# A change to a kernel

A Trainium2 kernel in Tile. Each change is traced through the code before it is run; then its result is given, and at the end why.

## The inputs

From the reference program:

~~~python
D_MODEL = 1024
BATCH = 1
SEQ = 1024
DEPTH = 1
DEC_BATCH = 1
DEC_SEQ = 256
PAST_LEN = 128
GRID_W = 64
N_HEADS = 8
HEAD_DIM = 64
ATTN_WIDTH = N_HEADS * HEAD_DIM
CONV_WIDTH = D_MODEL - ATTN_WIDTH
WIN_H_MAX = 8
WIN_W = 16
Q_COL_BLOCK = 16
K_COL_BLOCK = Q_COL_BLOCK + WIN_W
D_FF = 2816
PROJ_WIDTH = 3 * ATTN_WIDTH + 3 * CONV_WIDTH + 2 * D_MODEL
DEEPNORM_ALPHA = (2 * DEPTH) ** 0.25
DEEPNORM_BETA = (8 * DEPTH) ** -0.25
LN_EPS = 1e-5
kernel_name = 'hybrid_natten_shortconv_deepnorm_encoder'
_first_inputs = setup_inputs
_narrow_inputs = setup_inputs
~~~

The reference program's inputs, by name, type and shape:

~~~text
x_prompt: float32 [1, 1024, 1024]
x_sample: float32 [1, 256, 1024]
w_in: float32 [1, 1024, 5120]
b_in: float32 [1, 5120]
attn_rpb: float32 [1, 8, 15, 31]
sc_conv_w: float32 [1, 3, 512]
sc_conv_b: float32 [1, 512]
w_br_attn: float32 [1, 512, 1024]
w_br_conv: float32 [1, 512, 1024]
w_o: float32 [1, 1024, 1024]
b_o: float32 [1, 1024]
ln1_g: float32 [1, 1024]
ln1_b: float32 [1, 1024]
ffn_w_up: float32 [1, 1024, 5632]
ffn_b_up: float32 [1, 5632]
ffn_conv_w: float32 [1, 3, 5632]
ffn_conv_b: float32 [1, 5632]
ffn_w_down: float32 [1, 2816, 1024]
ffn_b_down: float32 [1, 1024]
ln2_g: float32 [1, 1024]
ln2_b: float32 [1, 1024]
~~~

## The kernel

This version passes the check below. Parts that the changes do not touch are left out, as marked.

~~~python
import math
from contextlib import ExitStack
import concourse.bass as bass
import concourse.tile as tile
from concourse import mybir
from concourse._compat import with_exitstack
from concourse.masks import make_identity
F32 = mybir.dt.float32
F32R = mybir.dt.float32r
BF16 = mybir.dt.bfloat16
AF = mybir.ActivationFunctionType
ALU = mybir.AluOpType
PSUM = bass.MemoryType.PSUM
DRAM = bass.MemoryType.DRAM
P = 128
D = 1024
NK = D // P
SEQS = (1024, 256)
T = sum(SEQS)
TP = SEQS[0]
NT = T // P
FFT = 22
NP = 4
ALPHA = 2.0 ** 0.25
# ... lines 25 to 30 left out
V_BIN, V_BUP, V_CW, V_CB, V_SW, V_SB, V_G1, V_B1 = 0, 40, 84, 216, 260, 272, 276, 284
NV = 292
@with_exitstack
def encoder_kernel(ctx: ExitStack, tc: tile.TileContext, a: dict, y_prompt, y_sample):
    nc = tc.nc
    def pool(name, side="left", bufs=1, space=None):
        kw = {} if space is None else {"space": space}
        if space is None:
            kw["side"] = side
        return tc.alloc_tile_pool(name=name, bufs=bufs, reuse_waits="tile", **kw)
    const = pool("const")
    wpool = pool("wpool")
# ... lines 43 to 54 left out
    for k in range(NK):
# ... lines 56 to 59 left out
        wh = wvp.tile([P, 512], F32R, name=f"wvh{k}")
        wl = wvp.tile([P, 512], F32R, name=f"wvl{k}")
        cuts = {0: (0, 256, 640, T), 1: (0, 640, T)}.get(k, (0, T))
        for c0, c1 in zip(cuts, cuts[1:]):
# ... lines 64 to 76 left out
    ident = const.tile([P, P], F32, name="ident")
    make_identity(nc, ident)
    def v(i):
        return vec[:, i:i + 1]
# ... lines 81 to 94 left out
    def load_w(src, n, lo_pool=False, hl=None):
# ... lines 96 to 98 left out
        wh = hp.tile([P, n], F32R, tag="wh", name="wh", bufs=hb)
        wl = hp.tile([P, n], F32R, tag="wl", name="wl", bufs=hb)
# ... lines 101 to 104 left out
    def passes(out, ops, first=True, last=True):
        n = len(ops)
        for i, (l, r) in enumerate(ops):
            nc.tensor.matmul(out, lhsT=l, rhs=r, start=(first and i == 0), stop=(last and i == n - 1))
# ... lines 109 to 111 left out
    def mm_feat(ppool, w, xh, xl, nk, evac):
        for c0, cn in CHUNKS:
            cs = slice(c0, c0 + cn)
            ps = ppool.tile([P, 512], F32, tag="ch", name="ps_ch")
            passes(ps[:, :cn], [op for k in range(nk) for op in feat_ops(*w, xh, xl, k, cs)])
            evac(ps[:, :cn], cs)
# ... lines 118 to 125 left out
    for ts in (range(8), range(8, NT)):
        ps = {t: pa.tile([P, 512], F32, tag="pa", name="ps_v") for t in ts}
# ... lines 128 to 142 left out
    at = pool("at")
# ... lines 144 to 146 left out
    ps_o = pool("ps_o", bufs=2, space=PSUM)
# ... lines 148 to 158 left out
    def proj_to(ft, ppool, dst, bias, scale=1.0, func=AF.Identity):
        proj(ft, ppool, lambda ps, cs: nc.scalar.activation(dst[:, cs], ps, func, bias=bias, scale=scale))
    def proj_steps(ft, name, bias, scale=1.0, done=None):
        w = load_w(a["w_in"][ft], 1024)
        dst = None
        for c0, cn in CHUNKS:
            cs = slice(c0, c0 + cn)
            ps = ch.tile([P, 512], F32, tag="ch", name="ps_ch")
# ... lines 167 to 171 left out
            if dst is None:
                dst = kqp.tile([P, T], F32, tag="raw", name=name)
# ... lines 174 to 190 left out
    def fill(n):
# ... lines 192 to 195 left out
    def prepare(j, hh):
# ... lines 197 to 203 left out
        for cs in (slice(0, 512), slice(512, TP), slice(TP, T)):
            nc.scalar.copy(q2[hs, cs], q[hs, cs])
            nc.scalar.copy(k2[hs, cs], k[hs, cs])
            nc.vector.tensor_copy(k2[os_, cs], k[hs, cs])
            nc.vector.tensor_tensor(q2[os_, cs], q[hs, cs], q2[hs, cs].bitcast(F32), ALU.subtract)
            (nc.gpsimd if hh else nc.vector).tensor_tensor(kl[hs, cs], k[hs, cs], k2[hs, cs].bitcast(F32), ALU.subtract)
        mm = at.tile([P, 3, P], F32, tag="mm", name="mm", bufs=2)
        nc.sync.dma_start(out=mm, in_=tab_p[h].rearrange("r q d k -> (r q) d k"))
        ms = at.tile([P, 96], F32, tag="ms", name="ms", bufs=2)
        for cb in range(4):
            nc.sync.dma_start(out=ms[32 * cb:32 * cb + 32, :], in_=tab_s[h].rearrange("r q d k -> (r q) (d k)"))
        mf = mm.rearrange("p d k -> p (d k)")
        te = []
        for lo, m0 in ((P, 384), (0, 640)):
            t = at.tile([P, 256], F32, tag="te", name="te", bufs=3)
            nc.gpsimd.tensor_tensor(t, mk[:, m0:m0 + 256], mf[:, lo:lo + 256], ALU.subtract)
            te.append(t)
        ti = at.tile([P, 384], F32, tag="ti", name="ti", bufs=2)
        nc.gpsimd.tensor_tensor(ti, mk[:, 0:384], mf, ALU.subtract)
        ts = tbs[hh]
        for f in range(2):
            for cb in range(4):
                pr = slice(32 * cb, 32 * cb + 32)
                c = 4 * f + cb
                b0, b1 = max(c - 1, 0), min(c + 2, 8)
                ws = slice(32 * (b0 - c + 1), 32 * (b1 - c + 1))
                nc.gpsimd.tensor_tensor(ts[pr, f, 32 * b0:32 * b1], mks[pr, f, ws], ms[pr, ws], ALU.subtract)
        head[j, hh] = (q2, k2, kl, [te[0]] + [ti] * 6 + [te[1]] + [ts[:, f, :] for f in range(2)])
    def prepare_v(j):
        vf = at.tile([P, NT, P], F32, tag="vf", name="vf", bufs=1)
        nc.sync.dma_start(out=vf, in_=v_dram[:, :, j * P:(j + 1) * P].rearrange("t p c -> p t c"))
        vh = at.tile([P, NT, P], F32R, tag="vh", name="vh", bufs=2)
        vl = at.tile([P, NT, P], F32R, tag="vl", name="vl", bufs=2)
        for ts in (slice(0, 5), slice(5, NT)):
            nc.scalar.copy(vh[:, ts], vf[:, ts])
            nc.vector.tensor_tensor(vl[:, ts], vf[:, ts], vh[:, ts].bitcast(F32), ALU.subtract)
        vals[j] = vf, vh, vl
    vals, probs, turned, yas, banks = {}, {}, {}, {}, {}
    def scores(n):
        j, hh, c = n // NU, n // 10 % 2, n % 10
        q2, k2, kl, tables = head[j, hh]
        hs = slice(hh * 64, hh * 64 + 64)
# ... lines 246 to 248 left out
        cq, ck = slice(c * P, (c + 1) * P), slice(b0 * P, b1 * P)
        passes(s_ps[:, :nk], [(q2[:, cq], k2[:, ck]), (q2[hs, cq], kl[hs, ck])])
        st = at.tile([P, 4], F32, tag="stat", name="stat", bufs=4)
        sp = at.tile([P, 384], F32, tag="sp", name="sp", bufs=5)
        nc.vector.tensor_tensor_reduce(out=sp[:, :nk], in0=s_ps[:, :nk], in1=tables[c], scale=1.0, scalar=BIG,
                                       op0=ALU.add, op1=ALU.min, accum_out=st[:, 0:1])
        nc.scalar.activation(sp[:, :nk], sp[:, :nk], AF.Exp, bias=st[:, 0:1], scale=-1.0, accum_out=st[:, 1:2])
        nc.vector.reciprocal(st[:, 2:3], st[:, 1:2])
        nc.gpsimd.tensor_tensor(sp[:, :nk], sp[:, :nk], st[:, 2:3].to_broadcast([P, nk]), ALU.mult)
# ... lines 258 to 261 left out
    def turn(m):
        b, qs = m % 10, reached(m)
        lone = {3: 2, 4: 0}.get(b)
        t_ps = ps_t.tile([P, 384], F32, tag="t", name="t_ps")
        for i, c in enumerate(qs):
            sp, b0 = probs[m - b + c]
            nc.tensor.transpose(t_ps[:, i * P:(i + 1) * P], sp[:, (b - b0) * P:(b - b0 + 1) * P], ident)
        i0, i1 = (0, len(qs)) if lone is None else (0, 2) if lone else (1, 3)
        cs = slice(i0 * P, i1 * P)
        ph = at.tile([P, 384], F32R, tag="ph", name="ph", bufs=2)
        pl = at.tile([P, 384], F32R, tag="pl", name="pl", bufs=2)
        nc.scalar.copy(ph[:, cs], t_ps[:, cs])
        nc.vector.tensor_tensor(pl[:, cs], t_ps[:, cs], ph[:, cs].bitcast(F32), ALU.subtract)
        pt = None
        if lone is not None:
            pt = at.tile([P, P], F32, tag="pt", name="pt", bufs=1)
            nc.vector.tensor_copy(pt, t_ps[:, lone * P:(lone + 1) * P])
        turned[m] = ph, pl, pt, lone, i0, i1
    def outputs(m):
# ... lines 281 to 283 left out
        cs = slice(i0 * P, i1 * P)
        def place(i, n):
            c = qs[i]
            return banks[c // 4][:, c % 4 * P:(c % 4 + n) * P]
        if b in (0, 3, 8):
            bank = ps_o.tile([P, 512], F32, tag="o", name="o_ps")
            banks[{0: 0, 3: 1, 8: 2}[b]] = bank
            if b < 8:
                nc.tensor.matmul(bank, lhsT=zeros[:, :P], rhs=zeros, start=True, stop=False)
        if lone is not None:
            nc.tensor.matmul(place(lone, 1), lhsT=vf[:, b, :], rhs=pt, start=False, stop=(b == 4))
        passes(place(i0, i1 - i0), [(vh[:, b, :], ph[:, cs]), (vh[:, b, :], pl[:, cs]), (vl[:, b, :], ph[:, cs])],
               first=(b == 8), last=b in (7, 9))
        if b == 0 and hh == 0:
            yas[j] = at.tile([P, T], F32, tag="yaf", name="yaf", bufs=1)
        hs = slice(hh * 64, hh * 64 + 64)
        done = {4: (0, 0, 512), 7: (1, 512, TP), 9: (2, TP, T)}.get(b)
        if done:
            g, c0, c1 = done
            nc.scalar.activation(yas[j][hs, c0:c1], banks[g][hs, :c1 - c0], AF.Identity, bias=vec[hs, V_BIN + 8 + j:V_BIN + 9 + j])
# ... lines 304 to 306 left out
    pe_order.__enter__()
    prepare_v(0)
    fill(3 * PER)
    prepare(0, 0)
    fill(LEAD)
    start, total, units = 3 * PER + LEAD, (2 * NP + NPRE) * PER, NP * NU
    for n in range(units + LAG_V):
        j = n // NU
        if n < units:
            if n % NU == 1:
                prepare(j, 1)
            if n % NU == 17 and j + 1 < NP:
                fill(max(PER * (2 * j + 5) - filled[0], 0))
# ... lines 320 to 322 left out
        fill(quota * 2 // 7)
        if 0 <= n - LAG_T < units:
            turn(n - LAG_T)
        fill(quota * 5 // 7 - quota * 2 // 7)
        if n >= LAG_V:
            outputs(n - LAG_V)
            if (n - LAG_V) % NU == 14 and j + 1 < NP:
                prepare_v((n - LAG_V) // NU + 1)
        fill(quota - quota * 5 // 7)
    fill(total - filled[0])
    pe_order.__exit__(None, None, None)
    ps_o.release()
    ps_t.release()
    ps_s.release()
    ch.release()
# ... lines 338 to 372 stand in the diff
        gcv = tmp.tile([P, T], F32, tag="t5", name="gcv")
        proj_to(20 + ct, cc, gcv, v(V_BIN + 20 + ct))
        cu = tmp.tile([P, T], F32, tag="t5", name="cu")
        for cs in PARTS:
            nc.vector.tensor_tensor(block_view(cu, cs), blocked(gcv[:, cs], cs), blocked(u[:, cs], cs), ALU.mult)
        cv = tmp.tile([P, T], F32, tag="t5", name="cv")
        nc.scalar.activation(cv, cu, AF.Identity, bias=v(V_SB + ct), scale=v(V_SW + 4 + ct))
        shift_add(cv, cu, v(V_SW + ct), v(V_SW + 8 + ct))
        yr = tmp.tile([P, T], F32, tag="t5", name="yr")
# ... lines 382 to 389 stand in the diff
        nc.sync.dma_start(out=gc_dram[d], in_=sig)
# ... lines 391 to 402 stand in the diff
        if d < NPRE:
            nc.scalar.activation(gc, gc, AF.Sigmoid)
        w = load_w(a["w_brc"][d], 512)
        mf = tmp.tile([P, T], F32, tag="t5", name="mf")
        def merge(ps, cs):
# ... lines 408 to 429 stand in the diff
    def lns_tile():
        return const.tile([P, 8], F32, tag="lns", name="lns", bufs=3)
    def ln_var(t, s):
# ... lines 433 to 558 stand in the diff
                ks = slice(k * P, (k + 1) * P)
                for m, (l, r) in enumerate(((wh, xh_), (wh, xl_), (wl, xh_))):
# ... lines 561 to 581 stand in the diff
            nc.vector.scalar_tensor_tensor(o[:, s:s + n - 1], c[:, s + 1:s + n], w2, o[:, s:s + n - 1], ALU.mult, ALU.add)
        def ends():
            taps(TP, T - TP)
# ... lines 585 to 649 stand in the diff
        if n >= ND:
# ... lines 651 to 743 stand in the diff
    def acc(t, half, ps):
        cs = slice(half * 512, (half + 1) * 512)
        if t < NT - 1:
            nc.vector.tensor_tensor_reduce(out=ys[t][:, cs], in0=ys[t][:, cs], in1=ps, scale=1.0, scalar=0.0,
                                           op0=ALU.add, op1=ALU.add, accum_out=ss[t][:, 6 + half:7 + half])
        else:
            nc.vector.tensor_tensor(ys[t][:, cs], ys[t][:, cs], ps, ALU.add)
            nc.vector.bn_stats(stats[t][:, half, :], ys[t][:, cs])
    def centre(t, c, eng):
        if eng is nc.vector:
            eng.scalar_tensor_tensor(zs[t][:, c], ys[t][:, c], ss[t][:, 0:1], g2[:, c], ALU.subtract, ALU.mult)
        else:
            nc.scalar.activation(zs[t][:, c], ys[t][:, c], AF.Identity, bias=ss[t][:, 5:6])
            eng.tensor_tensor(zs[t][:, c], zs[t][:, c], g2[:, c], ALU.mult)
    def finish(t, c):
        nc.vector.scalar_tensor_tensor(zs[t][:, c], zs[t][:, c], ss[t][:, 3:4], b2[:, c], ALU.mult, ALU.add)
    def finish_pool(t, c):
        nc.scalar.activation(zs[t][:, c], zs[t][:, c], AF.Identity, scale=ss[t][:, 3:4])
        nc.gpsimd.tensor_tensor(zs[t][:, c], zs[t][:, c], b2[:, c], ALU.add)
    def store(t, c):
        dst, t0 = (y_prompt, t) if t < 8 else (y_sample, t - 8)
        nc.sync.dma_start(out=dst[t0 * P:(t0 + 1) * P, c], in_=zs[t][:, c])
    def mean(t):
        s = ss[t]
        nc.vector.tensor_scalar(s[:, 0:1], s[:, 6:7], s[:, 7:8], 1.0 / D, ALU.add, ALU.mult)
        nc.vector.tensor_scalar(s[:, 5:6], s[:, 0:1], -1.0, None, ALU.mult)
        nc.scalar.activation(zs[t], ys[t], AF.Square, bias=s[:, 5:6], accum_out=s[:, 1:2])
        centre(t, slice(0, D), nc.gpsimd)
    def var(s):
        nc.vector.tensor_scalar(s[:, 2:3], s[:, 1:2], 1.0 / D, EPS, ALU.mult, ALU.add)
        nc.scalar.activation(s[:, 3:4], s[:, 2:3], AF.Sqrt)
    def rstd(s):
        ve, r, e = s[:, 2:3], s[:, 3:4], s[:, 4:5]
        yield nc.vector.reciprocal(r, r)
        yield nc.vector.tensor_scalar(e, r, r, ve, ALU.mult, ALU.mult)
        yield nc.vector.tensor_scalar(e, e, -0.5, 1.5, ALU.mult, ALU.add)
        yield nc.vector.tensor_tensor(r, r, e, ALU.mult)
    CUT = 768
    def token(t, mm):
        end = t == NT - 1
        ss.append(lns_tile())
        zs.append(dy.tile([P, D], F32, tag="z", name="z", bufs=3))
        acc(t, 0, mm(0))
        if t > 0:
            var(ss[t - 1])
        if t > 1:
            finish(t - 2, slice(0, CUT))
            store(t - 2, slice(0, D))
        chain = rstd(ss[t - 1]) if t > 0 else iter(())
        if end:
            for _ in chain:
                pass
        acc(t, 1, mm(1))
        next(chain, None)
        if not end:
            mean(t)
        for _ in chain:
# ... lines 801 to 825 stand in the diff
    nc.vector.tensor_scalar(s[:, 2:3], s[:, 1:2], EPS, None, ALU.add)
    finish_pool(t - 1, slice(512, D))
    store(t - 1, slice(512, D))
    nc.scalar.activation(s[:, 3:4], s[:, 2:3], AF.Sqrt)
    centre(t, slice(640, D), nc.gpsimd)
    centre(t, slice(0, 640), nc.vector)
    chain = rstd(s)
    next(chain)
    next(chain)
    finish(t - 1, slice(0, 512))
    store(t - 1, slice(0, 512))
    for _ in chain:
        pass
    finish_pool(t, slice(640, D))
    finish(t, slice(0, 640))
# ... lines 841 to 847 stand in the diff
    import ml_dtypes
    def col_ok(q, k):
        s = np.clip(q - 8, 0, 48)
        return (k >= s) & (k < s + 16)
    def win(c, b0, b1):
        q = 8 * c + np.arange(8)
        k = 8 * np.arange(b0, b1)[:, None] + np.arange(8)
        return col_ok(q[:, None, None], k)
    rs = np.clip(np.arange(16) - 4, 0, 8)
    row = (np.arange(16) >= rs[:, None]) & (np.arange(16) < rs[:, None] + 8)
    parts = []
    for c, b0, b1 in ((1, 0, 3), (0, 0, 2), (7, 6, 8)):
        ok = row[:, None, None, :, None] & win(c, b0, b1)[None, :, :, None, :]
        parts.append(np.where(ok, 0.0, BIG).reshape(P, -1))
# ... lines 862 to 870 left out
def kernel(**inputs):
    import numpy as np
    import concourse.bacc as bacc
# ... lines 874 to 878 left out
    vecs = np.concatenate([
# ... lines 880 to 882 left out
        cols(i["ln1_g"][0]), cols(i["ln1_b"][0])], axis=1)
    def blocks(x):
        return x.reshape(-1, 8, 8, D).transpose(1, 0, 2, 3).reshape(-1, D)
# ... lines 886 to 888 left out
    rows, e = np.arange(16), np.arange(8)
    tab = flat[:, 7 + 31 * np.arange(31)[:, None, None, None] - e[:, None, None] + e[:, None] + 8 * np.arange(3)]
    mask_p, mask_s = _masks()
    arrays = {
        "x_prompt": x_p, "x_sample": x_s,
        "xT": np.concatenate([blocks(x_p), blocks(x_s)], axis=0).T,
        "vecs": vecs,
        "w_in": wtiles(i["w_in"][0], 8),
        "w_v": i["w_in"][0][:, 1024:1536],
        "w_bra": wtiles(i["w_br_attn"][0], 4),
        "w_brc": wtiles(i["w_br_conv"][0], 4),
        "w_o": i["w_o"][0],
        "w_up": wtiles(i["ffn_w_up"][0], 8),
        "w_down": i["ffn_w_down"][0],
        "b_o": i["b_o"], "b_down": i["ffn_b_down"],
        "ln1_g": i["ln1_g"], "ln1_b": i["ln1_b"], "ln2_g": i["ln2_g"], "ln2_b": i["ln2_b"],
        "tab_p": tab[:, 15 - rows[:, None] + rows].transpose(0, 1, 3, 5, 2, 4).reshape(8, 16, 8, 3, P),
        "tab_s": tab[:, 15 - rows[:4, None] + rows[:4]].transpose(0, 1, 3, 5, 2, 4).reshape(8, 4, 8, 3, 32),
# ... lines 907 to 913 stand in the diff
    with tile.TileContext(nc, schedule_with_timeline_sim=True) as tc:
        encoder_kernel(tc, aps, *outs)
    r = run_bass_kernel_spmd(nc, [{f"in_{k}": x for k, x in arrays.items()}], core_ids=[0])
    return (r.results[0]["out_0"].reshape(1, SEQS[0], D), r.results[0]["out_1"].reshape(1, SEQS[1], D))
~~~

## The check

Each version is built for the chip and then run in the instruction-level simulator with its race detector on. The run must end, and the outputs must be finite and agree with the reference within bounds. A version can fail by a data race, a semaphore race, a deadlock, NaN or inf, wrong values, a read of memory that it has not written, or a refusal by the build. The simulator fills memory that was never written with NaN and refuses most reads of bytes that still belong to an earlier tile. Tile gives a tile its slot at its first write; tiles of one tag take their slots in the order in which the code first writes them, while other ready work may be reordered; a deadlock over slots is found when the kernel is built.

## Change 1, to the kernel above

~~~diff
--- before.py
+++ after.py
@@ -338,35 +338,43 @@
     at.release()
     kqp.release()
     cc = pool("cc", bufs=8, space=PSUM)
+    tmp = pool("tmp", "right", bufs=4)
+    sigs = {}
+    def gate_a(d):
+        sigs[d] = tmp.tile([P, T], F32, tag="t5", name="siga")
+        proj_to(24 + d, cc, sigs[d], v(V_BIN + 24 + d), func=AF.Sigmoid)
+    for d in range(2):
+        gate_a(d)
     wpool.release()
-    gp = pool("gp")
+    gp_b = pool("gp_b")
+    gp_a = pool("gp_a")
+    ring = pool("ring", bufs=8)
     wpool = pool("wpool2")
-    ring = pool("ring", bufs=8)
-    ya = gp.tile([P, 2 * NP, T], F32R, tag="g", name="ya")
-    tmp = pool("tmp", "right", bufs=4)
+    def halves_tile(name):
+        return [p.tile([P, NP, T], F32R, tag="g", name=name) for p in (gp_a, gp_b)]
+    ya = halves_tile("ya")
     for j in range(NP):
-        yf = tmp.tile([P, T], F32, tag="t5", name="yf")
+        yf = ring.tile([P, T], F32, tag="m", name="yf")
         nc.sync.dma_start(out=yf, in_=ya_dram[j])
-        nc.scalar.copy(ya[:, j, :], yf)
-        nc.vector.tensor_tensor(ya[:, NP + j, :], yf, ya[:, j, :].bitcast(F32), ALU.subtract)
+        nc.scalar.copy(ya[0][:, j, :], yf)
+        nc.vector.tensor_tensor(ya[1][:, j, :], yf, ya[0][:, j, :].bitcast(F32), ALU.subtract)
     ma = []
     for d in range(NK):
-        sig = tmp.tile([P, T], F32, tag="t5", name="siga")
-        proj_to(24 + d, cc, sig, v(V_BIN + 24 + d), func=AF.Sigmoid)
+        if d not in sigs:
+            gate_a(d)
+        sig = sigs.pop(d)
         w = load_w(a["w_bra"][d], 512)
         m = ring.tile([P, T], F32, tag="m", name="ma")
-        mm_feat(cc, w, [ya[:, i, :] for i in range(NP)], [ya[:, NP + i, :] for i in range(NP)], NP,
+        mm_feat(cc, w, [ya[0][:, i, :] for i in range(NP)], [ya[1][:, i, :] for i in range(NP)], NP,
                 lambda ps, cs: nc.vector.tensor_tensor(m[:, cs], ps, sig[:, cs], ALU.mult))
         ma.append(m)
-    def shift_add(c, src, w0, w2, part=slice(0, T)):
+    def shift_add(c, src, w0, w2):
         s = 0
         for n in SEQS:
-            if part.start <= s < part.stop:
-                d = s - part.start
-                nc.vector.scalar_tensor_tensor(c[:, s + 1:s + n], src[:, d:d + n - 1], w0, c[:, s + 1:s + n], ALU.mult, ALU.add)
-                nc.vector.scalar_tensor_tensor(c[:, s:s + n - 1], src[:, d + 1:d + n], w2, c[:, s:s + n - 1], ALU.mult, ALU.add)
+            nc.vector.scalar_tensor_tensor(c[:, s + 1:s + n], src[:, s:s + n - 1], w0, c[:, s + 1:s + n], ALU.mult, ALU.add)
+            nc.vector.scalar_tensor_tensor(c[:, s:s + n - 1], src[:, s + 1:s + n], w2, c[:, s:s + n - 1], ALU.mult, ALU.add)
             s += n
-    yc = gp.tile([P, 2 * NP, T], F32R, tag="g", name="yc")
+    yc = halves_tile("yc")
     for ct in range(NP):
         u = tmp.tile([P, T], F32, tag="t5", name="u")
         proj_to(12 + ct, cc, u, v(V_BIN + 12 + ct))
@@ -382,8 +390,8 @@
         proj_to(16 + ct, cc, yr, v(V_BIN + 16 + ct))
         for cs in PARTS:
             nc.vector.tensor_tensor(blocked(yr[:, cs], cs), blocked(yr[:, cs], cs), block_view(cv, cs), ALU.mult)
-        nc.scalar.copy(yc[:, ct, :], yr)
-        nc.vector.tensor_tensor(yc[:, NP + ct, :], yr, yc[:, ct, :].bitcast(F32), ALU.subtract)
+        nc.scalar.copy(yc[0][:, ct, :], yr)
+        nc.vector.tensor_tensor(yc[1][:, ct, :], yr, yc[0][:, ct, :].bitcast(F32), ALU.subtract)
     for d in range(NPRE, NK):
         sig = tmp.tile([P, T], F32, tag="t5", name="sigc")
         proj_to(32 + d, cc, sig, v(V_BIN + 32 + d), func=AF.Sigmoid)
@@ -391,12 +399,12 @@
     tmp.release()
     xp.release()
     HALF = T // 2
-    xq1 = pool("xq1", "right")
-    x_first = [xq1.tile([P, 4, HALF], F32R, name=f"x{part}1") for part in "hl"]
-    mp_ = pool("mpool", "right")
-    mh = [mp_.tile([P, T], F32R, name=f"mh{d}") for d in range(NK)]
-    ml = [mp_.tile([P, T], F32R, name=f"ml{d}") for d in range(NK)]
-    tmp = pool("tmp6", "right", bufs=3)
+    HT = NT // 2
+    xqa = pool("xqa", "right")
+    def x_tile(name):
+        return xqa.tile([P, 4, HALF], F32R, tag="x", name=name, bufs=8)
+    mx = [[[x_tile(f"m{part}{h}{c}") for part in "hl"] for c in range(2)] for h in range(2)]
+    tmp = pool("tmp6", "right", bufs=4)
     for d in range(NK):
         gc = tmp.tile([P, T], F32, tag="t5", name="gc")
         nc.sync.dma_start(out=gc, in_=gc_dram[d])
@@ -408,22 +416,27 @@
             nc.vector.tensor_tensor(gc[:, cs], ps, gc[:, cs], ALU.mult)
             eng = nc.vector if d == NK - 1 else nc.gpsimd
             eng.tensor_tensor(block_view(mf, cs), blocked(gc[:, cs], cs), blocked(ma[d][:, cs], cs), ALU.add)
-        mm_feat(cc, w, [yc[:, i, :] for i in range(NP)], [yc[:, NP + i, :] for i in range(NP)], NP, merge)
-        for cs in (slice(0, 512), slice(512, TP), slice(TP, T)):
-            nc.scalar.copy(mh[d][:, cs], mf[:, cs])
-            nc.vector.tensor_tensor(ml[d][:, cs], mf[:, cs], mh[d][:, cs].bitcast(F32), ALU.subtract)
+        mm_feat(cc, w, [yc[0][:, i, :] for i in range(NP)], [yc[1][:, i, :] for i in range(NP)], NP, merge)
+        for c0, c1 in ((0, HALF), (HALF, TP), (TP, T)):
+            h, o = c0 // HALF, c0 // HALF * HALF
+            hi, lo = (x[:, d % 4, c0 - o:c1 - o] for x in mx[h][d // 4])
+            nc.scalar.copy(hi, mf[:, c0:c1])
+            nc.vector.tensor_tensor(lo, mf[:, c0:c1], hi.bitcast(F32), ALU.subtract)
     tmp.release()
     cc.release()
-    p0 = pool("p0", bufs=1, space=PSUM)
+    st = [pool("st0", bufs=2, space=PSUM)]
     sm = pool("sm", bufs=2, space=PSUM)
-    big = pool("big", bufs=4, space=PSUM)
-    y = gp.tile([P, NT, D], F32, tag="g", name="y")
-    t7 = pool("t7", "right")
+    big = pool("big", bufs=2, space=PSUM)
+    yh = [p.tile([P, HT, D], F32, tag="g", name=n) for p, n in ((gp_a, "ya1"), (gp_b, "yb1"))]
+    t7 = pool("t7")
+    wx = pool("wx")
     bo = t7.tile([P, D], F32, name="bo")
     nc.scalar.dma_start(out=bo, in_=a["b_o"].to_broadcast([P, D]))
     x1_dram = dram.tile([NT, P, D], F32, name="x1_dram")
     h_dram = dram.tile([FFT, P, T], F32, name="h_dram")
     stats = [const.tile([P, 2, 6], F32, name=f"st{t}") for t in range(NT)]
+    def yrow(t):
+        return yh[t // HT][:, t % HT, :]
     def x_rows(t, cs):
         src, t0 = (a["x_prompt"], t) if t < 8 else (a["x_sample"], t - 8)
         return src[t0 * P:(t0 + 1) * P, cs]
@@ -433,126 +446,152 @@
         nc.vector.bn_aggr(s[:, 0:2], stats[t])
         nc.vector.tensor_scalar(s[:, 2:3], s[:, 1:2], EPS, None, ALU.add)
         nc.scalar.activation(s[:, 3:4], s[:, 2:3], AF.Sqrt)
-    def ln_rstd(s):
+    def ln_end(t, s, dst):
         mu, ve, r, e = s[:, 0:1], s[:, 2:3], s[:, 3:4], s[:, 4:5]
         nc.vector.reciprocal(r, r)
         nc.vector.tensor_scalar(e, r, r, ve, ALU.mult, ALU.mult)
         nc.vector.tensor_scalar(e, e, -0.5, 1.5, ALU.mult, ALU.add)
         nc.vector.tensor_tensor(r, r, e, ALU.mult)
         nc.vector.scalar_tensor_tensor(e, mu, -1.0, r, ALU.mult, ALU.mult)
-        return mu, r, e
-    x1 = [y[:, :, k * P:(k + 1) * P] for k in range(NK)]
+        nc.scalar.activation(dst, yrow(t), AF.Identity, bias=e, scale=r)
+        nc.scalar.dma_start(out=x1_dram[t], in_=dst)
     KORDER = (0, 4, 1, 5, 2, 6, 3, 7)
-    def x1_step(k, t0, t1):
+    def x1_step(k, t0, t1, rows=None):
         cn = (t1 - t0) * P
         pz = sm.tile([P, 512], F32, tag="sm", name="pz")
         for i, t in enumerate(range(t0, t1)):
-            nc.tensor.transpose(pz[:, i * P:(i + 1) * P], y[:, t, k * P:(k + 1) * P], ident)
-        nc.scalar.activation(x1[k][:, t0:t1, :], pz[:, :cn].rearrange("p (t c) -> p t c", c=P), AF.Identity,
-                             bias=v(V_B1 + k), scale=v(V_G1 + k))
+            src = yrow(t) if rows is None else rows
+            nc.tensor.transpose(pz[:, i * P:(i + 1) * P], src[:, k * P:(k + 1) * P], ident)
+        nc.scalar.activation(yh[t0 // HT][:, t0 % HT:t0 % HT + t1 - t0, k * P:(k + 1) * P],
+                             pz[:, :cn].rearrange("p (t c) -> p t c", c=P), AF.Identity, bias=v(V_B1 + k), scale=v(V_G1 + k))
     def wo_mm(ps, w, t, k):
-        (wh, wl), ts_ = w[k // 2], slice(t * P, (t + 1) * P)
-        passes(ps, [(mh[k][:, ts_], wh[:, k % 2, :]), (ml[k][:, ts_], wh[:, k % 2, :]), (mh[k][:, ts_], wl[:, k % 2, :])],
+        (wh, wl), (mh, ml) = w[k // 2], mx[t // HT][k // 4]
+        c = slice(t % HT * P, (t % HT + 1) * P)
+        passes(ps, [(mh[:, k % 4, c], wh[:, k % 2, :]), (ml[:, k % 4, c], wh[:, k % 2, :]), (mh[:, k % 4, c], wl[:, k % 2, :])],
                first=(k == 0), last=(k == NK - 1))
     ORDER = (1, 2, 6, 7, 4, 5, 3)
-    xops = {1: x_first}
+    xops = {}
     def xsplit(p, k, src):
         hi, lo = (o[:, k, :].rearrange("p (t c) -> p t c", c=P) for o in xops[p])
         nc.scalar.copy(hi, src)
         nc.vector.tensor_tensor(lo, src, hi.bitcast(F32), ALU.subtract)
     def sub(dst, p, q):
         nc.vector.tensor_tensor(dst, p, q, ALU.subtract)
-    B = {(r, c): [x1[4 * r + k][:, 5 * c:5 * c + 5, :] for k in range(4)] for r in range(2) for c in range(2)}
-    def ln_end(t, s):
-        mu, r, nmr = ln_rstd(s)
-        nc.scalar.activation(y[:, t, :], y[:, t, :], AF.Identity, bias=nmr, scale=r)
-        nc.scalar.dma_start(out=x1_dram[t], in_=y[:, t, :])
-    after = {3: (0, 4), 5: (4, 6), 7: (6, 8)}
+    B = {(r, c): [yh[c][:, :, (4 * r + k) * P:(4 * r + k + 1) * P] for k in range(4)] for r in range(2) for c in range(2)}
+    after = {2: (0, 3), 4: (3, 5), 7: (5, 8), 8: (8, 9)}
     ET = mybir.EngineType
     order = tc.manual_schedule(engines={ET.PE, ET.DVE, ET.Activation, ET.Pool, ET.SP})
+    wo = []
     for half in range(2):
         cs = slice(half * 512, (half + 1) * 512)
-        w = []
+        wo.append([])
         for kk in range(4):
             src = a["w_o"][kk * 256:(kk + 1) * 256, cs].rearrange("(k p) c -> p k c", p=P)
             raw = wpool.tile([P, 2, 512], F32, tag="wraw" if kk % 2 == 0 else "wh", name="woraw", bufs=2)
             nc.sync.dma_start(out=raw, in_=src)
-            wh = ring.tile([P, 2, 512], F32R, tag="m", name="woh")
-            wl = ring.tile([P, 2, 512], F32R, tag="m", name="wol")
+            if half == 0:
+                wh, wl = (ring.tile([P, 2, 512], F32R, tag="m", name=n) for n in ("woh", "wol"))
+            elif kk == 0:
+                wh, wl = (wpool.tile([P, 2, 512], F32R, tag="wl", name=n, bufs=2) for n in ("woh", "wol"))
+            else:
+                wh, wl = (wx.tile([P, 2, 512], F32R, name=f"{n}{kk}") for n in ("woh", "wol"))
             nc.scalar.copy(wh, raw)
             (nc.gpsimd if half == 0 else nc.vector).tensor_tensor(wl, raw, wh.bitcast(F32), ALU.subtract)
-            w.append((wh, wl))
-        if half == 1:
-            order.__enter__()
-        fill = []
-        early = {}
-        if half == 0:
-            for t in range(2):
-                early[t] = sm.tile([P, 512], F32, tag="sm", name="ps_o")
+            wo[half].append((wh, wl))
+    early = [sm.tile([P, 512], F32, tag="sm", name="ps_o") for t in range(2)]
+    for k in range(NK):
+        for t in range(2):
+            wo_mm(early[t], wo[0], t, k)
+    order.__enter__()
+    fill = []
+    for t, half in [(0, 0), (1, 0), (0, 1), (1, 1)] + [(t, half) for t in range(2, NT) for half in range(2)]:
+        cs = slice(half * 512, (half + 1) * 512)
+        xb = t7.tile([P, 512], F32, tag="xb", name="xb", bufs=2)
+        nc.sync.dma_start(out=xb, in_=x_rows(t, cs))
+        nc.vector.scalar_tensor_tensor(xb, xb, ALPHA, bo[:, cs], ALU.mult, ALU.add)
+        if t < 2 and half == 0:
+            ps = early[t]
+        else:
+            ps = big.tile([P, 512], F32, tag="big", name="ps_o")
             for k in range(NK):
-                for t in range(2):
-                    wo_mm(early[t], w, t, k)
-        for t in range(NT):
-            xb = t7.tile([P, 512], F32, tag="xb", name="xb", bufs=2)
-            nc.sync.dma_start(out=xb, in_=x_rows(t, cs))
-            nc.vector.scalar_tensor_tensor(xb, xb, ALPHA, bo[:, cs], ALU.mult, ALU.add)
-            ps = early.get(t)
-            if ps is None:
-                ps = big.tile([P, 512], F32, tag="big", name="ps_o")
-                for k in range(NK):
-                    wo_mm(ps, w, t, k)
-                    if fill:
-                        fill.pop(0)()
-            last = half == 1 and t == NT - 1
-            if last:
+                wo_mm(ps, wo[half], t, k)
+                if fill:
+                    fill.pop(0)()
+        if t == 9 and half == 0:
+            for k in range(4):
+                sub(B[0, 1][k][:, 0:3, :], B[0, 1][k][:, 0:3, :], B[0, 0][k][:, 0:3, :])
+        nc.vector.tensor_tensor(yrow(t)[:, cs], ps, xb, ALU.add)
+        nc.vector.bn_stats(stats[t][:, half, :], yrow(t)[:, cs])
+        if half == 1 and t < NT - 1:
+            s = lns_tile()
+            ln_var(t, s)
+            ln_end(t, s, yrow(t))
+            if t in after:
+                fill += [lambda: None] * 8 + [lambda k=k, t=t: x1_step(k, *after[t]) for k in KORDER]
+            if t in (6, 7):
+                p = t - 5
+                xops[p] = [x_tile(f"x{part}{p}") for part in "hl"]
                 for k in range(4):
-                    xsplit(1, k, B[0, 0][k])
-            nc.vector.tensor_tensor(y[:, t, cs], ps, xb, ALU.add)
-            nc.vector.bn_stats(stats[t][:, half, :], y[:, t, cs])
-            if half == 1 and not last:
-                s = lns_tile()
-                ln_var(t, s)
-                ln_end(t, s)
-                if t in after:
-                    fill += [lambda: None] * 8 + [lambda k=k, t=t: x1_step(k, *after[t]) for k in KORDER]
+                    xsplit(p, k, B[p - 1, 0][k])
+    wx.release()
     t7.release()
-    mp_.release()
+    wpool.release()
     ring.release()
-    wpool.release()
-    big.release()
-    xq = pool("xq", "right")
-    for p in ORDER[1:]:
-        xops[p] = [xq.tile([P, 4, HALF], F32R, name=f"x{part}{p}") for part in "hl"]
+    for p in (6, 7):
+        xops[p] = [x_tile(f"x{part}{p}") for part in "hl"]
+    xqb = pool("xqb", "right")
+    for p in (4, 5):
+        xops[p] = [xqb.tile([P, 4, HALF], F32R, name=f"x{part}{p}") for part in "hl"]
+    t2 = xqb.tile([P, 4, HALF], F32, tag="x3h", name="t2")
+    row9 = xqb.tile([P, D], F32, tag="x3l", name="row9")
     uw = pool("uw", "right")
-    LOOK = 2
-    raws, sums, wops, slots, cpair = {}, {}, {}, {}, {}
-    NS = 7 * FFT
+    seq = [(i, p) for p in ORDER for i in range(2)] + [(i, p) for i in range(2, FFT) for p in ORDER]
+    pos = {ip: n for n, ip in enumerate(seq)}
+    NS = len(seq)
+    raws, sums, wops, slots, c1, c2 = {}, {}, {}, {}, {}, {}
+    split = set()
     def up_load(i, g):
         if i < FFT:
-            raws[i, g] = uw.tile([P, 1024], F32, tag="ur", name="ur", bufs=3)
+            raws[i, g] = uw.tile([P, 1024], F32, tag=f"ur{g}", name="ur", bufs=2)
             nc.sync.dma_start(out=raws[i, g], in_=a["w_up"][i + g * FFT])
-    def up_sums(i):
-        r1, r2 = raws[i, 0], raws[i, 1]
-        a11, a12, a21, a22 = r1[:, :512], r1[:, 512:], r2[:, :512], r2[:, 512:]
-        S = uw.tile([P, 3, 512], F32, tag="us", name="us", bufs=1)
-        sums[i] = {1: a11, 6: S[:, 1], 7: a21, 5: S[:, 0], 2: a12, 4: a22, 3: S[:, 2]}
-        return [lambda: nc.gpsimd.tensor_tensor(S[:, 0], a21, a22, ALU.add),
-                lambda: nc.gpsimd.tensor_tensor(S[:, 1], S[:, 0], a11, ALU.subtract),
-                lambda: nc.gpsimd.tensor_tensor(a21, a11, a21, ALU.subtract),
-                lambda: nc.gpsimd.tensor_tensor(S[:, 2], a12, S[:, 1], ALU.subtract)]
+    def blocks4(i):
+        return [raws[i, g][:, c * 512:(c + 1) * 512] for g in range(2) for c in range(2)]
+    def gsub(dst, p, q, op=ALU.subtract):
+        nc.gpsimd.tensor_tensor(dst, p, q, op)
+    def sums_a(i):
+        if i < FFT:
+            a11, a12, a21, a22 = blocks4(i)
+            s1 = sums[i] = uw.tile([P, 512], F32, tag="us", name="us", bufs=2)
+            gsub(s1, a21, a22, ALU.add)
+            gsub(a21, a11, a21)
+    def sums_b(i):
+        a11 = blocks4(i)[0]
+        gsub(a11, sums[i], a11)
+    def sums_c(i):
+        a11, a12, a21, a22 = blocks4(i)
+        gsub(a22, a12, a11)
     def up_weights(n):
-        i, j = divmod(n, 7)
-        if i >= FFT:
+        if n >= NS or n in split:
             return
-        wh = uw.tile([P, 512], F32R, tag="uh", name="uh", bufs=LOOK + 1)
-        wl = uw.tile([P, 512], F32R, tag="ul", name="ul", bufs=LOOK + 1)
-        src = sums[i][ORDER[j]] if j > 1 else raws[i, 0][:, j * 512:(j + 1) * 512]
+        split.add(n)
+        i, p = seq[n]
+        a11, a12, a21, a22 = blocks4(i)
+        src = {1: a11, 2: a12, 6: a11, 7: a21, 4: a22, 5: sums[i], 3: a22}[p]
+        wh = uw.tile([P, 512], F32R, tag="uh", name="uh", bufs=2)
+        wl = uw.tile([P, 512], F32R, tag="ul", name="ul", bufs=2)
         nc.scalar.copy(wh, src)
         nc.vector.tensor_tensor(wl, src, wh.bitcast(F32), ALU.subtract)
         wops[n] = wh, wl
+        if p == 1:
+            sums_b(i)
+        if p == 4:
+            sums_c(i)
+            up_load(i + 2, 0)
+        if p == 3:
+            up_load(i + 2, 1)
     def product(n):
-        ps = (p0 if n % 4 == 0 else p1).tile([P, 2, 512], F32, tag="st", name="ps_up")
-        (wh, wl), (xh_, xl_) = wops[n], xops[ORDER[n % 7]]
+        ps = st[n % 4 // 2].tile([P, 2, 512], F32, tag="st", name="ps_up")
+        (wh, wl), (xh_, xl_) = wops.pop(n), xops[seq[n][1]]
         for h in range(2):
             xs = slice(h * 320, (h + 1) * 320)
             for k in range(4):
@@ -561,21 +600,22 @@
                     nc.tensor.matmul(ps[:, h, :320], lhsT=l[:, ks], rhs=r[:, k, xs], start=(k + m == 0), stop=(k + m == 5))
         slots[n] = ps[:, :, :320]
     def evict(n):
-        i, j = divmod(n, 7)
+        i, p = seq[n]
         ps = slots.pop(n)
-        if j == 0:
-            cpair[i] = [up.tile([P, T], F32, tag="c", name="c", bufs=3)]
-        if j == 3:
-            cpair[i].append(up.tile([P, T], F32, tag="c", name="c", bufs=3))
-        halves = [c[:, h * HALF:(h + 1) * HALF].rearrange("p (b c) -> p b c", b=2) for c in cpair[i] for h in range(2)]
-        p = ORDER[j]
         if p == 1:
-            nc.scalar.copy(halves[1], ps)
-        for d, q in {1: (), 2: ((0, 1),), 6: ((1, 1),), 7: ((3, 1),), 4: ((2, 3),), 5: ((3, 3), (1, 1)), 3: ((1, 1),)}[p]:
-            nc.vector.tensor_tensor(halves[d], ps, halves[q], ALU.add)
-    def conv(i, g, o):
-        f, c = i + g * FFT, cpair[i][g]
+            c1[i] = last_c if i == FFT - 1 else uw.tile([P, T], F32, tag="c", name="c", bufs=2)
+        if p == 7:
+            c2[i] = up.tile([P, T], F32, tag="c", name="c", bufs=2)
+        e1, o1, e2, o2 = (c[:, h * HALF:(h + 1) * HALF].rearrange("p (b c) -> p b c", b=2) if c is not None else None
+                          for c in (c1[i], c2.get(i)) for h in range(2))
+        if p == 1:
+            nc.scalar.copy(o1, ps)
+        for d, q in {1: (), 2: ((e1, o1),), 6: ((o1, o1),), 7: ((o2, o1),), 4: ((e2, o2),), 5: ((o2, o2), (o1, o1)), 3: ((o1, o1),)}[p]:
+            nc.vector.tensor_tensor(d, ps, q, ALU.add)
+    def conv(i, g):
+        f, c = i + g * FFT, (c1, c2)[g].pop(i)
         w0, w2 = cw[0][:, f:f + 1], cw[2][:, f:f + 1]
+        o = up.tile([P, T], F32, tag="o", name="o", bufs=2)
         nc.scalar.activation(o, c, AF.Identity, bias=beff[:, f:f + 1], scale=cw[1][:, f:f + 1])
         def taps(s, n):
             nc.vector.scalar_tensor_tensor(o[:, s + 1:s + n], c[:, s:s + n - 1], w0, o[:, s + 1:s + n], ALU.mult, ALU.add)
@@ -585,65 +625,67 @@
             e0, e2 = o[:, 0:T:TP], o[:, TP - 1:T:T - TP]
             nc.vector.tensor_scalar(e0, e0, nw0[:, f:f + 1], None, ALU.add)
             nc.vector.tensor_scalar(e2, e2, nw2[:, f:f + 1], None, ALU.add)
-        return lambda: taps(0, TP), ends
-    def o_tile():
-        return up.tile([P, T], F32, tag="o", name="o", bufs=2)
-    up_load(0, 0)
-    up_load(0, 1)
-    up_load(1, 0)
-    s = lns_tile()
-    ln_var(NT - 1, s)
-    up_weights(0)
-    ln_end(NT - 1, s)
-    up_weights(1)
-    for f in up_sums(0):
-        f()
-    up_load(1, 1)
-    product(0)
-    for k in range(4):
-        xsplit(2, k, B[1, 0][k])
-        for kk in KORDER[2 * k:2 * k + 2]:
-            x1_step(kk, 8, 10)
-    sm.release()
-    p1 = pool("p1", bufs=3, space=PSUM)
-    product(1)
-    up_weights(2)
-    for k in range(4):
-        t2 = uw.tile([P, 5, P], F32, tag="t2", name="t2", bufs=2)
-        sub(B[0, 1][k], B[0, 1][k], B[0, 0][k])
-        sub(t2, B[1, 1][k], B[0, 1][k])
-        xsplit(6, k, t2)
-        sub(B[0, 0][k], t2, B[0, 0][k])
-        sub(B[1, 0][k], B[1, 0][k], t2)
-    product(2)
-    up_weights(3)
-    for p, b in ((7, B[0, 0]), (4, B[1, 0]), (5, B[0, 1]), (3, B[1, 1])):
+        return o, lambda: taps(0, TP), ends
+    later = {}
+    def at_slot(n, f):
+        later.setdefault(n, []).append(f)
+    def value_conv(i, e):
+        o, body, ends = conv(i, 1)
+        at_slot(e, body)
+        at_slot(e + 1, ends)
+        at_slot(e, lambda: gate_conv(i, e, o))
+    def gate_conv(i, e, u):
+        o, body, ends = conv(i, 0)
+        def gated():
+            nc.scalar.activation(o, o, AF.Gelu_apprx_tanh)
+            nc.gpsimd.tensor_tensor(o, o, u, ALU.mult)
+            nc.sync.dma_start(out=h_dram[i], in_=o)
+        at_slot(e + 1, body)
+        at_slot(e + 2, ends)
+        at_slot(e + 2, gated)
+    at_slot(13, lambda: value_conv(0, 14))
+    at_slot(17, lambda: value_conv(1, 17))
+    for i in range(2, FFT):
+        at_slot(pos[i, 3], lambda i=i: value_conv(i, pos[i, 3] + 1))
+        at_slot(pos[i, 1] - 3, lambda i=i: sums_a(i))
+    def form(p, k):
+        if p == 6:
+            sub(B[0, 1][k][:, 3:5, :], B[0, 1][k][:, 3:5, :], B[0, 0][k][:, 3:5, :])
+            t = t2[:, k, :].rearrange("p (t c) -> p t c", c=P)
+            sub(t, B[1, 1][k], B[0, 1][k])
+            xsplit(6, k, t)
+        elif p == 7:
+            t = t2[:, k, :].rearrange("p (t c) -> p t c", c=P)
+            sub(B[0, 0][k], t, B[0, 0][k])
+            xsplit(7, k, B[0, 0][k])
+        elif p == 4:
+            t = t2[:, k, :].rearrange("p (t c) -> p t c", c=P)
+            sub(B[1, 0][k], B[1, 0][k], t)
+            xsplit(4, k, B[1, 0][k])
+        else:
+            xsplit(p, k, B[0 if p == 5 else 1, 1][k])
+    def x3_tiles():
+        xops[3] = [xqb.tile([P, 4, HALF], F32R, tag=f"x3{part}", name=f"x{part}3") for part in "hl"]
+    for j, p in enumerate((6, 7, 4, 5, 3)):
+        if p == 3:
+            at_slot(2 * j + 2, x3_tiles)
         for k in range(4):
-            xsplit(p, k, b[k])
-        if p == 7:
-            product(3)
-            up_weights(4)
-            up_weights(5)
-            up_load(2, 0)
-    gp.release()
-    dn = pool("dn")
-    up = pool("up")
-    for n in range(3):
-        evict(n)
+            at_slot(2 * j + 2 + k // 2, lambda p=p, k=k: form(p, k))
     GROUPS = (range(0, 4), range(4, 7), range(7, NT))
-    RES, DEEP = 14, 3
+    DEEP = 5
+    RES, NRING, NH = 10, 6, DEEP + 3
+    ND = len(GROUPS) * FFT
     hs, ws, loaded = {}, {}, {}
-    ND = len(GROUPS) * FFT
     def dn_load(n):
         if n >= ND:
             return
         g, i = divmod(n, FFT)
         c0, cn = GROUPS[g][0] * P, len(GROUPS[g]) * P
-        hr = dn.tile([P, 512], F32, tag="hr", name="hr", bufs=2)
-        nc.sync.dma_start(out=hr[:, :cn], in_=h_dram[i][:, c0:c0 + cn])
+        hr = dnraw[:, 2, n % 2 * 512:n % 2 * 512 + cn]
+        nc.sync.dma_start(out=hr, in_=h_dram[i][:, c0:c0 + cn])
         wr = None
         if g == 0 or i >= RES:
-            wr = dn.tile([P, D], F32, tag="wr", name="wr", bufs=2)
+            wr = dnraw[:, n % 2, :]
             nc.sync.dma_start(out=wr, in_=a["w_down"][i * P:(i + 1) * P, :])
         loaded[n] = hr, wr, cn
     def dn_split(n):
@@ -651,93 +693,100 @@
             return
         i = n % FFT
         hr, wr, cn = loaded.pop(n)
-        fh = dw.tile([P, 512], F32R, tag="fh", name="fh", bufs=DEEP + 2)
-        fl = dw.tile([P, 512], F32R, tag="fl", name="fl", bufs=DEEP + 2)
-        nc.scalar.copy(fh[:, :cn], hr[:, :cn])
-        nc.vector.tensor_tensor(fl[:, :cn], hr[:, :cn], fh[:, :cn].bitcast(F32), ALU.subtract)
+        fh, fl = (dwa.tile([P, 512], F32R, tag=tag, name=tag, bufs=NH) for tag in ("fh", "fl"))
+        nc.scalar.copy(fh[:, :cn], hr)
+        nc.vector.tensor_tensor(fl[:, :cn], hr, fh[:, :cn].bitcast(F32), ALU.subtract)
         hs[n] = fh, fl
-        if wr is not None:
-            wt = dw.tile([P, 2, D], F32R, name=f"wd{i}") if i < RES else dw.tile([P, 2, D], F32R, tag="wd", name="wd", bufs=4)
-            nc.scalar.copy(wt[:, 0], wr)
-            nc.vector.tensor_tensor(wt[:, 1], wr, wt[:, 0].bitcast(F32), ALU.subtract)
-            ws[n] = wt
+        if wr is None:
+            ws[n] = ws[n - FFT]
+            return
+        if i < RES:
+            wt = (dwa if i < 6 else dwb).tile([P, 2, D], F32R, name=f"wd{i}")
         else:
-            ws[n] = ws[n - FFT]
+            wt = dwb.tile([P, 2, D], F32R, tag="wd", name="wd", bufs=NRING)
+        nc.scalar.copy(wt[:, 0], wr)
+        nc.vector.tensor_tensor(wt[:, 1], wr, wt[:, 0].bitcast(F32), ALU.subtract)
+        ws[n] = wt
     upto = [0]
     def dn_next():
         dn_split(upto[0])
         dn_load(upto[0] + 2)
         upto[0] += 1
-    later = {}
-    def at_slot(n, f):
-        later.setdefault(n, []).append(f)
-    def value_conv(i):
-        o = o_tile()
-        body, ends = conv(i, 1, o)
-        at_slot(7 * i + 7, body)
-        at_slot(7 * i + 8, ends)
-        return o
-    def gate_conv(i, u):
-        o = o_tile()
-        body, ends = conv(i, 0, o)
-        def gated():
-            nc.scalar.activation(o, o, AF.Gelu_apprx_tanh)
-            nc.gpsimd.tensor_tensor(o, o, u, ALU.mult)
-            nc.sync.dma_start(out=h_dram[i], in_=o)
-        at_slot(7 * i + 8, body)
-        at_slot(7 * i + 9, ends)
-        at_slot(7 * i + 9, gated)
-    values = {}
-    for n in range(4, NS + 3):
-        i, j = divmod(n, 7)
+    for g in range(2):
+        for i in range(2):
+            up_load(i, g)
+    for i in range(2):
+        sums_a(i)
+    s = lns_tile()
+    ln_var(NT - 1, s)
+    up_weights(0)
+    ln_end(NT - 1, s, row9)
+    def run_slot(n):
+        todo = later.get(n, [])
+        while todo:
+            todo.pop(0)()
+    for n in range(NS + 3):
         if n < NS - 2:
             product(n)
-        if n <= NS:
+        up_weights(n + 1)
+        if n == 1:
+            for k in KORDER:
+                x1_step(k, NT - 1, NT, row9)
+            big.release()
+            sm.release()
+            st.append(pool("st1", bufs=2, space=PSUM))
+        if n == pos[FFT - 1, 1]:
+            dnraw = gp_b.tile([P, HT, D], F32, tag="g", name="dnraw")
+            last_c = dnraw[:, 3:5, :].rearrange("p a b -> p (a b)")[:, :T]
+        if n <= 7:
+            run_slot(n)
+        if n == 7:
+            gp_a.release()
+            up = pool("up")
+        if 0 < n <= NS:
             evict(n - 1)
-        if j == 0:
-            gate_conv(i - 1, values.pop(i - 1))
-        up_weights(n + LOOK)
+        if n == NS - 5:
+            for m in range(2):
+                dn_load(m)
         if n == NS - 3:
             product(n + 1)
+            up_weights(n + 2)
             product(n + 2)
             uw.release()
-            xq.release()
-            xq1.release()
-            dw = pool("dw", "right")
-            for m in range(2):
-                dn_load(m)
-        if n < NS:
-            if j == 6:
-                values[i] = value_conv(i)
-            if j == 3:
-                up_load(i + 2, 0)
-            if j == 0:
-                up_load(i + 1, 1)
-        for f in later.pop(n, ()):
-            f()
-        if j == 4 and i + 1 < FFT:
-            for f in up_sums(i + 1):
-                f()
-        if NS - 2 <= n <= NS:
+            xqb.release()
+            xqa.release()
+            dwa = pool("dwa", "right")
+            dwb = pool("dwb", "right")
+        run_slot(n)
+        if NS - 3 <= n <= NS:
             dn_next()
     up.release()
-    p1.release()
-    p0.release()
+    for p in reversed(st):
+        p.release()
     dp = pool("dp", bufs=8, space=PSUM)
     dy = pool("dy")
-    gr, br, g2, b2 = (dy.tile([P, D], F32, name=n) for n in ("gr", "br", "g2", "b2"))
-    bd = dy.tile([P, D], F32, tag="z", name="bd", bufs=3)
-    for dst, n in ((gr, "ln1_g"), (br, "ln1_b"), (bd, "b_down"), (g2, "ln2_g"), (b2, "ln2_b")):
+    gr, br = dnraw[:, 3, :], dnraw[:, 4, :]
+    g2, b2 = (dy.tile([P, D], F32, name=n) for n in ("g2", "b2"))
+    ss, zs, ys = [], [], {}
+    def row_load(dst, n):
         nc.scalar.dma_start(out=dst, in_=a[n].to_broadcast([P, D]))
-    nc.gpsimd.tensor_scalar(gr, gr, ALPHA, None, ALU.mult)
-    nc.vector.scalar_tensor_tensor(br, br, ALPHA, bd, ALU.mult, ALU.add)
-    ss, zs, ys = [], [], {}
+    def residual_rows(n):
+        if n == 1:
+            bd.append(dy.tile([P, D], F32, tag="z", name="bd", bufs=3))
+            for dst, name in ((gr, "ln1_g"), (br, "ln1_b"), (bd[0], "b_down")):
+                row_load(dst, name)
+        if n == 4:
+            nc.vector.tensor_scalar(gr, gr, ALPHA, None, ALU.mult)
+            nc.vector.scalar_tensor_tensor(br, br, ALPHA, bd[0], ALU.mult, ALU.add)
+        if n == 11:
+            row_load(g2, "ln2_g")
+            row_load(b2, "ln2_b")
     def y_load(t):
-        if t < NT:
-            ys[t] = dy.tile([P, D], F32, tag="y", name="y2", bufs=3)
-            nc.sync.dma_start(out=ys[t], in_=x1_dram[t])
-            nc.gpsimd.tensor_tensor(ys[t], ys[t], gr, ALU.mult)
-            nc.gpsimd.tensor_tensor(ys[t], ys[t], br, ALU.add)
+        ys[t] = dy.tile([P, D], F32, tag="y", name="y2", bufs=4)
+        nc.sync.dma_start(out=ys[t], in_=x1_dram[t])
+    def y_residual(t):
+        nc.vector.tensor_tensor(ys[t], ys[t], gr, ALU.mult)
+        nc.vector.tensor_tensor(ys[t], ys[t], br, ALU.add)
     def dn_mm(ps, n, at, half, first, last):
         (fh, fl), wt, ts_, cs = hs[n], ws[n], slice(at * P, (at + 1) * P), slice(half * 512, (half + 1) * 512)
         passes(ps, [(fh[:, ts_], wt[:, 0, cs]), (fl[:, ts_], wt[:, 0, cs]), (fh[:, ts_], wt[:, 1, cs])], first=first, last=last)
@@ -801,25 +850,33 @@
             pass
         if 0 < t < NT - 1:
             finish_pool(t - 1, slice(CUT, D))
+    bd = []
     for g, ts in enumerate(GROUPS):
         n0 = g * FFT
-        banks = {(t, half): dp.tile([P, 512], F32, tag="dn", name="ps_dn") for t in ts for half in range(2)}
+        free = [dp.tile([P, 512], F32, tag="dn", name="ps_dn") for t in ts for half in range(2)]
+        if g == 0:
+            free = free[4:] + free[:4]
+        banks = {(t, half): free.pop(0) for t in ts for half in range(2)}
         for n in range(n0, n0 + FFT - DEEP):
             for at, t in enumerate(ts):
                 for half in range(2):
                     dn_mm(banks[t, half], n, at, half, n == n0, False)
             dn_next()
-            if g == 0 and n in (8, 10, 12):
-                y_load((n - 8) // 2)
+            if g == 0:
+                residual_rows(n)
+            at, odd = divmod(n - n0 - 6, 2)
+            if 0 <= at < len(ts):
+                (y_residual if odd else y_load)(ts[at])
         for at, t in enumerate(ts):
             def mm(half):
                 for n in range(n0 + FFT - DEEP, n0 + FFT):
                     dn_mm(banks[t, half], n, at, half, False, n == n0 + FFT - 1)
                 return banks[t, half]
+            if at < 2:
+                dn_next()
+                dn_next()
             token(t, mm)
-            y_load(t + 3)
-            if at < DEEP - 1 or t == ts[-1]:
-                dn_next()
+        dn_next()
     s = ss[t]
     nc.vector.bn_aggr(s[:, 0:2], stats[t])
     nc.vector.tensor_scalar(s[:, 5:6], s[:, 0:1], -1.0, None, ALU.mult)
@@ -841,7 +898,7 @@
     store(t, slice(0, 640))
     store(t, slice(640, D))
     order.__exit__(None, None, None)
-    for p in (dy, dn, const, dw, dp):
+    for p in (dy, gp_b, const, dwb, dwa, dp):
         p.release()
 def _masks():
     import numpy as np
@@ -907,7 +964,7 @@
         "mask_p": mask_p, "mask_s": mask_s,
     }
     arrays = {k: np.ascontiguousarray(x) for k, x in arrays.items()}
-    nc = bacc.Bacc("TRN2", target_bir_lowering=False, num_devices=1, dynamic_dma_scratch_size=1024)
+    nc = bacc.Bacc("TRN2", target_bir_lowering=False, num_devices=1, dynamic_dma_scratch_size=256)
     aps = {k: nc.dram_tensor(f"in_{k}", x.shape, mybir.dt.from_np(x.dtype), kind="ExternalInput").ap()
            for k, x in arrays.items()}
     outs = [nc.dram_tensor(f"out_{n}", (s, D), F32, kind="ExternalOutput").ap() for n, s in enumerate(SEQS)]
~~~

### Trace

1. Hunks, in order.
 - PSUM pool `cc`, then `tmp` (right, 4 bufs) moves up. Two gates run early.
 - `gp` splits into `gp_b`/`gp_a`. `yf` goes to `ring` tag "m".
 - `yc` becomes halves.
 - `mh`/`ml` become eight `xqa` tiles of tag "x", later reused for `xops`.
 - PSUM becomes `st0` 2, `sm` 2, `big` 2. `y` becomes `yh[0..1]`.
 - Both `w_o` halves are split before `order.__enter__()`; the token loop is interleaved.
 - New `seq` with rows 0 and 1 paired. `ur0`, `ur1`, `us`, `uh`, `ul` and `c` get 2 bufs in `uw`; `c2` and `o` are in `up`.
 - New slot scheduling through `later`.
 - `dnraw` staging, `dwa`/`dwb`, token prologue, residual rows, releases, scratch 1024 to 256.

2. Pool stacks. Left: `gp_b, gp_a, ring, wpool, t7, wx`, released `wx, t7, wpool, ring`, then `gp_a`, with `up` on `gp_b`. Right: `xqa, xqb, uw`, released `uw, xqb, xqa`, then `dwa, dwb`. All are last-in-first-out. PSUM: `st0` holds 2 x 4 KiB = 4 banks, `sm` 2, `big` 2, in total 8; `big` then `sm` go before `st1` takes 4. This closes.

3. Space in the up phase: `xqa` 8 x 10240 = 81920; `xqb` 4 x 10240 + 10240 + 10240 = 61440; `uw` 16384 + 4096 + 4096 + 4096 + 10240 = 38912; `gp_b` 20480; `gp_a` or `up` 20480. The sum is 223232 bytes. Against 224 KiB = 229376 less 256 scratch, about 5,700 bytes remain for `const`. Printed members of `const` are `ident` 512, `stats` about 640, `lns` 96. The rest of `const` is left out, so the total cannot be formed. A risk, not a finding.

4. Tag "x": are the eight `mx` slots free when reused? `xops[1]` is written after t=6, half 1. `mx[0]` is read for t up to 4, whose matmuls precede on PE. `xops[2]` follows at t=7. `xops[6]` and `xops[7]` replace `mx[1]` after the last token. Closed.

5. Is `B[0,0]` final at t=6? `fill` gets 8 blanks and 8 steps after (2,1). (3,0) pops the blanks, (3,1) pops the steps for rows 0 to 2. Rows 3 and 4 are appended after (4,1) and popped at (5,1). So rows 0 to 4 are transposed before `xsplit(1, ...)`. Rows 5 to 7 pop at (8,1), before the `sub` at t=9, half 0. Row 8 pops at (9,1). Row 9 comes from `row9` at n=1. Closed.

6. Weight sums: `sums_b` makes a11 = S1 - a11 after p=1 is split; `sums_c` makes a22 = a12 - a11 after p=4 is split; `up_load(i + 2, 0)` follows. `sums_a(2)` is at slot 14 - 3 = 11, and `up_weights(12)` in the same trip has already called `up_load(2, 1)`. `us` for i=2 reuses i=0, whose last read is the split of n=10, made at n=9. Closed.

7. Operands: product 4 needs `xops[6]`, formed in slots 2 and 3; product 6 needs `xops[7]`, slots 4 and 5; product 8, slots 6 and 7; product 10, slots 8 and 9; product 12, slots 10 and 11. `gp_a` is released at n=7 after `form(4, ...)`. The second `run_slot(n)` finds an emptied list. PSUM slot 4 reuses 0, evicted at n=1. Closed.

8. Tag "c" in `uw`: `c1[i] = last_c if i == FFT - 1 else uw.tile([P, T], F32, tag="c", name="c", bufs=2)`. `evict(0)` takes one slot for `c1[0]`, `evict(1)` the other for `c1[1]`. The third tile is `c1[2]`: `seq[14]` = (2, 1), evicted at n=15 by `nc.scalar.copy(o1, ps)`. Is `c1[0]` finished by then?
 `at_slot(13, lambda: value_conv(0, 14))` runs in slot 13. It places the value taps in slot 14, value ends in 15 and `gate_conv(0, 14)` in 14. That pops `c1[0]`, does the ACT pass in slot 14, and places `at_slot(e + 1, body)` = 15 and `at_slot(e + 2, ends)` = 16. `ends` calls `taps(TP, T - TP)`, which reads `c`. So the last reads of `c1[0]` come from DVE in slot 16, after `evict(14)` is emitted at n=15.

9. Does the wait of step 8 resolve? Under `tc.manual_schedule(engines={ET.PE, ET.DVE, ET.Activation, ET.Pool, ET.SP})` the emission order is taken as the engines' order. The ACT copy into `c1[2]` at n=15 waits for the gate ends. DVE can still do slot 15: value ends and gate body need only earlier ACT work.
 Next at n=16 comes `up_weights(17)`: 17 is (2, 7), not yet split, so it emits ACT `nc.scalar.copy(wh, src)` and DVE `tensor_tensor(wl, src, wh...)`. The ACT copy is behind the blocked `c1[2]` copy. The DVE subtract waits for that `wh`, and the gate ends of slot 16 stand behind the subtract on DVE. The Trainium skill calls the ScalarE and VectorE queues strict FIFO, so neither engine can pass its head.
 The cycle is ACT `c1[2]` copy, DVE ends of slot 16, DVE `wl` 17, ACT `wh` 17, ACT `c1[2]` copy. It does not depend on timing.

10. Can a different slot serve? `c1[1]` is read only from slot 17 on, by `value_conv(1, 17)` and `gate_conv(1, 17)`, with ends in slot 19, so it is later still. In steady state no such conflict occurs: `c1[2]` ends in slot 23 and `c1[4]` is first written at n=29. `c1[3]` at n=22 takes `c1[1]`'s slot, free after slot 19. Only the pairing of rows 0 and 1 makes the third tile too early.

11. Remaining places. `c2[2]` at n=18 follows value ends at 15. `o` tiles for row 1 at slot 17 follow `gated` at 16. At n=151 the three last products use `st1, st0, st0`, whose earlier users are evicted. `dnraw` is first written after `yh[1]` is last used, and `gr`, `br` take `last_c`'s rows after its conv. `dwa` and `dwb` total 163840 bytes with `gp_b` 20480 and `dy` 36864, below step 3's peak. Nothing else opens.

12. Ranking: the tag "c" cycle holds on every timing if the manual order binds ACT and DVE, and it is met when slots are given out at build. The space margin of step 3 is only a possibility. The forecast is a deadlock at the first write of `c1[2]`.

Verdict before the run: it deadlocks (chance of passing: 14 in 100).

### Result

The version deadlocked.

~~~text
DeadlockException: Deadlock detected!
Tile c_8206 (needed by I-8207, InstTensorCopy from kernel.py::612) is waiting for a slot of tag 'c' (without tag= or offset=, a tile's tag is its name) of pool 'uw' (bufs=2); all of that tag's slots are held by c_7698, c_7737.
If the tiles on a line above must be live at the same time, raise bufs= for their tag or give some of them another tag.
  line 971, in kernel: with tile.TileContext(nc, schedule_with_timeline_sim=True) as tc:
~~~

## Trying a fix

Steps 8 to 10 found it: c_8206 is `c1[2]`, and c_7698 and c_7737, `c1[0]` and `c1[1]`, hold both slots of tag 'c' in 'uw'. Row 0's gate ends must leave slot 16; moving its convolutions one slot earlier spends no further SBUF.

~~~diff
--- before.py
+++ after.py
@@ -644,5 +644,5 @@
         at_slot(e + 2, ends)
         at_slot(e + 2, gated)
-    at_slot(13, lambda: value_conv(0, 14))
+    at_slot(12, lambda: value_conv(0, 13))
     at_slot(17, lambda: value_conv(1, 17))
     for i in range(2, FFT):
~~~

`c2[0]` is final after `evict(10)` at n=11 and `c1[0]` after `evict(12)` at n=13, so conv calls in slots 12 and 13 read finished tiles. Gate ends fall in slot 15; the only DVE split ahead, `wl` 16, needs an ACT copy emitted before the blocked one, so the wait resolves. The `c` and `o` tiles of `up` are freed earlier too. A later fault that the deadlock hid remains possible. Chance of passing: 77 in 100.

The patched version passed the check.

The pass confirms that row 0's gate `ends` in slot 15 no longer block the third `c` tile, and that no fault hidden by the deadlock fails the check; the patched version was not run on a chip. The patch cures the fault. It keeps `bufs=2`, the pairing of rows 0 and 1 and the order value before gate, and gives up only one slot of delay for row 0. Row 1 needs no mending.

## Why change 1 failed

Under a manual schedule, on the engines that it lists, an instruction that waits for a slot holds its engine's queue, so no read that frees the slot may stand behind it, behind work that needs its tile, or behind work that waits for something queued behind either. `tc.manual_schedule` fixes the order; the Trainium skill states that the ScalarE and VectorE queues are strict FIFO. Before the change, `c` had `bufs=3`: row 0's last taps ran in slot 9, before the tag's fourth tile, row 1's second, was first written at n=11.

On a chip. The build stops while the instructions are being ordered, so no program exists and nothing reaches a chip.

The trace in hindsight. The forecast was right, by steps 8 and 9. The cycle through `up_weights(17)` is valid. Step 9 leaves out a shorter link: at n=16, `evict(15)` emits a VectorE add that reads `c1[2]`, ahead of the gate `ends` in `run_slot(16)`.

Step 10 is false in "`c1[1]` is read only from slot 17 on, by `value_conv(1, 17)`": row 1's evictions read it as `o1` from n=4, and `value_conv` pops `c2`; of the two conv calls only `gate_conv` reads `c1`. Its release after slot 19 stands. Also false there: "Only the pairing of rows 0 and 1 makes the third tile too early"; the patched version keeps the pairing and starts row 0's convolutions one slot earlier.

Step 3 rested on left-out `const` tiles; the patched version has the same pools, which settles that doubt.

To carry over. When the order of work over a small tag is changed under a manual schedule, find for each new tile the slot of the last read of the tile it replaces, and check, for the engines that the schedule lists, that no read that frees it is emitted behind an instruction on its engine that needs the new tile, or that waits for work which another engine has queued behind such an instruction.
